# A change to a kernel

A Trainium2 kernel in Tile. Each change is traced through the code before it is run; then its result is given, and at the end why.

## The inputs

From the reference program:

~~~python
D_MODEL = 1024
BATCH = 1
SEQ = 256
DEPTH = 2
CHUNK = 64
PLE_DIM = 256
N_A_LAYERS = DEPTH // 2
N_B_LAYERS = DEPTH - N_A_LAYERS
N_DENSE = (DEPTH + 1) // 2
N_MOE = DEPTH // 2
RET_HEADS = 4
RET_QK_DIM = D_MODEL // RET_HEADS
RET_V_DIM = 2 * RET_QK_DIM
RET_QK_WIDTH = RET_HEADS * RET_QK_DIM
RET_V_WIDTH = RET_HEADS * RET_V_DIM
ROPE_BASE = 10000.0
ATT_HEADS = 16
ATT_HEAD_DIM = D_MODEL // ATT_HEADS
ATT_WIDTH = ATT_HEADS * ATT_HEAD_DIM
LEFT_CHUNKS = 8
BAND = (LEFT_CHUNKS + 1) * CHUNK
REL_CLIP = 256
N_REL = REL_CLIP + CHUNK
D_FF_DENSE = 2816
N_EXPERTS = 8
TOP_K = 2
D_FF_EXPERT = 3584
EPS = 1e-6
HEAD_DIM = 64
N_SB = 6
N_DSA = 6
N_IDX = 8
IDX_DIM = 64
TOPK_MAX = 256
N_HG = 4
HG_DK = 128
HG_DV = 64
D_FF = 4 * D_MODEL
ROPE_THETA = 500000.0
ROT_DIM = HEAD_DIM // 4
Q_BLOCK = 128
HG_CHUNK = 64
F_MIN = 1e-12
NEG = -1e30
W_SB = N_SB * HEAD_DIM
W_DSA = N_DSA * HEAD_DIM
W_HF = N_HG * HG_DK
W_HV = N_HG * HG_DV
IDX_SCALE = (IDX_DIM * N_IDX) ** -0.5
def setup_inputs(seed=0):
    out = dict(first_inputs(seed))
    for name, value in second_inputs(seed + 1).items():
        if name != "x":
            out[name + "_2"] = value
    return out
def setup_inputs(seed=0):
    import zlib
    import numpy as np
    out = dict(_drawn_inputs(seed))
    spreads = {}
    factors = {'norm_mix_2': 4.253,
     'qn_dsa_2': 8.0,
     'kn_dsa_2': 8.0,
     'hgrn_lb_2': 8.0,
     'hgrn_onorm_2': 8.0,
     'norm_mlp_2': 3.416}
    for name, (base, spread) in spreads.items():
        noise = np.random.default_rng([zlib.crc32(name.encode()), seed]).standard_normal(out[name].shape)
        drawn = base * np.exp(spread * noise) if base else spread * noise
        out[name] = __import__('jax').numpy.asarray(drawn.astype(out[name].dtype))
    for name, factor in factors.items():
        out[name] = (out[name] * factor).astype(out[name].dtype)
    return out
~~~

## The kernel

This version passes the check below. Parts that the changes do not touch are left out, as marked.

~~~python
# ... lines 1 to 4 stand in the diff
import concourse.tile as tile
from concourse import mybir
from concourse.bass_utils import run_bass_kernel_spmd
F32 = mybir.dt.float32
F32R = mybir.dt.float32r
BF = mybir.dt.bfloat16
I32 = mybir.dt.int32
AF = mybir.ActivationFunctionType
ALU = mybir.AluOpType
AX = mybir.AxisListType
PSUM = bass.MemoryType.PSUM
T, D, P = 256, 1024, 128
NB = T // P
KD = D // P
RH, RQK, RV = 4, 256, 512
FFD, FFE, NE, FF2 = 2816, 3584, 8, 4096
# ... lines 21 to 56 left out
    nj = FFD // P
# ... lines 58 to 76 left out
    nj = FFE // 256
# ... lines 78 to 107 left out
    nj = FF2 // 256
# ... lines 109 to 122 left out
    o, at = [], 0
# ... lines 124 to 132 left out
        at = 0
# ... lines 134 to 174 left out
class Stream:
# ... lines 176 to 184 left out
        self.raw, self.hl = {}, {}
# ... lines 186 to 200 left out
            t = pool.tile([P, 2048], F32, name="wraw")
# ... lines 202 to 205 left out
    def _split(self):
        i = self.n_hl
        _, c, _ = self.items[i]
        f = c.kt * c.n
        self.fill()
        hi = self.hl_pool.tile([P, 2048], F32R, name="whi")
        lo = self.hl_pool.tile([P, 2048], F32R, name="wlo")
# ... lines 213 to 216 left out
        self.hl[i] = tuple(x[:, :f].rearrange("p (k n) -> p k n", n=c.n) for x in (hi, lo))
        self.n_hl += 1
        self.fill()
    def get(self, key):
# ... lines 221 to 225 left out
        return self.hl.pop(i)
class Program:
    RAW, HL = 3, 3
# ... lines 229 to 236 stand in the diff
        mm(out, l[0], r[1], start=False, stop=False)
        mm(out, l[1], r[0], start=False, stop=stop)
    def split_psum(self, hi, lo, ps):
        self.nc.scalar.activation(hi, ps, AF.Copy)
        self.nc.vector.tensor_tensor(lo, ps, hi.bitcast(F32), op=ALU.subtract)
    def gain_row(self, ap, n=D, name="gain", pool=None):
        t = (pool or self.gains).tile([P, n], F32, name=name)
        self.nc.gpsimd.dma_start(t, bass.AP(tensor=ap.tensor, offset=ap.offset, ap=[[0, P], [1, n]]))
        return t
    def inv_rms(self, ss, n, scale=None, out=None):
# ... lines 247 to 260 left out
    def transposed(self, dst, src, b, kt):
        nc = self.nc
        for k0 in range(0, kt, 4):
            n = min(4, kt - k0)
            tp = self.bank("tp")
# ... lines 266 to 269 left out
    def xT_tiles(self):
        return (self.xt.tile([P, KD, T], F32R, name="xth"), self.xt.tile([P, KD, T], F32R, name="xtl"))
    def normed_T(self, h, gains, outs=None):
        outs = outs or [self.xT_tiles() for _ in gains]
        r = self.stat.tile([P, NB], F32, name="r")
        for b in range(NB):
            for n in range(2):
                sl = slice(n * 512, (n + 1) * 512)
                for g, o in zip(gains, outs):
                    xs = self.work.tile([P, 512], F32, name="xs", bufs=2)
                    self.nc.vector.tensor_tensor(xs, h[:, b, sl], g[:, sl], op=ALU.mult)
                    self.transposed([a[:, 4 * n:4 * n + 4] for a in o], xs, b, 4)
# ... lines 282 to 288 stand in the diff
        self.nc.scalar.activation(row, ps[:, :T], AF.Copy)
        return row
    def lin_tok(self, xT, keys, n, use, kts=4):
        ws = []
        for k in keys:
# ... lines 294 to 300 stand in the diff
                    self.mm3(ps[:, :n], [x[:, at, b * P:(b + 1) * P] for x in xT], [x[:, k, :] for x in w],
                             at == 0, at == total - 1)
                    at += 1
            use(b, ps[:, :n])
# ... lines 305 to 313 stand in the diff
                         [x[:, k, :] for x in xT], k == 0, k == KD - 1)
        return ps
    def accumulators(self):
        return [[self.bank("acc") for _ in range(2)] for _ in range(NB)]
    def down(self, acc, hT, keys, first, last, scale=None):
        ws = [self.w.get(k) for k in keys]
        rows = [[a[:, k, :] for a in w] for w in ws for k in range(w[0].shape[1])]
        for b in range(NB):
            xs = [[a[:, b * P:(b + 1) * P] for a in hT(k)] for k in range(len(rows))]
            order = [(n, k) for n in range(2) for k in range(len(rows))] if last else \
                [(n, k) for k in range(len(rows)) for n in range(2)]
            for n, k in order:
                self.mm3(acc[b][n], xs[k], [a[:, n * 512:(n + 1) * 512] for a in rows[k]],
                         first and k == 0, last and k == len(rows) - 1)
                if last and k == len(rows) - 1:
                    self.residual(b, n, acc[b][n], scale)
# ... lines 330 to 335 left out
    def at(self, name):
# ... lines 337 to 340 left out
    def run(self):
        tc, nc, io = self.tc, self.nc, self.io
        with ExitStack() as st, ExitStack() as self.later:
            pool = lambda name, bufs, **kw: st.enter_context(tc.tile_pool(name=name, bufs=bufs, **kw))
            raw_pool, hl_pool = pool("raw", self.RAW), pool("hl", self.HL)
# ... lines 346 to 352 stand in the diff
            self.h = self.keep.tile([P, NB, D], F32, name="h")
            self.ident = self.keep.tile([P, P], F32, name="ident")
            self.mhalf = self.keep.tile([P, 32], F32, name="mhalf")
# ... lines 356 to 367 left out
    def rotary_tables(self, pool, tmp, rt):
# ... lines 369 to 385 left out
        row = self.row_of(tmp, rt)
        for quarter, dst in ((0.0, s2), (0.25, c2)):
# ... lines 388 to 401 left out
            nc.vector.tensor_tensor(dst[:, 0, :], dst[:, 0, :], row, op=ALU.mult)
            nc.scalar.activation(dst[:, 1, :], dst[:, 0, :], AF.Copy, scale=-1.0 if dst is s2 else 1.0)
        return c2, s2
# ... lines 405 to 411 stand in the diff
            v = pool.tile([P, NB, RH, RV], F32, name="v")
            for n in range(RH):
                self.lin_tok(xT, [("v", n, 0), ("v", n, 4)], 512,
                             lambda b, ps: nc.scalar.activation(v[:, b, n, :], ps, AF.Copy, scale=r[:, b:b + 1]))
                if n == 0:
                    with tc.tile_pool(name="rot", bufs=1) as tmp:
                        c2, s2 = self.rotary_tables(pool, tmp, r)
            on = {}
            def rotated(key):
# ... lines 421 to 423 left out
                o = pool.tile([P, 2, T], F32, name=key[0] + "T", bufs=2)
                nc.vector.tensor_tensor(o, ps, c2, op=ALU.mult)
                for f in range(2):
# ... lines 427 to 433 stand in the diff
                                         start=f == 0, stop=f == 1)
                s = pool.tile([P, 384], F32, name="s", bufs=2)
                nc.vector.tensor_tensor(s, ps[:, :384], decay[:, h, :], op=ALU.mult)
# ... lines 437 to 443 stand in the diff
                    junk = self.work.tile([P, D], BF, name="junk")
                    ss = self.small.tile([P, 1], F32, name="ss")
                    nc.scalar.activation(junk[:, :RV], po, AF.Square, accum_out=ss)
                    rn = self.inv_rms(ss, 1, 1.0 / RV)
                    nc.vector.scalar_tensor_tensor(on[h][:, b, :], po, rn, gn, op0=ALU.mult, op1=ALU.mult)
            goT = {}
            def gated(h):
                goT[h] = (pool.tile([P, 4, T], F32R, name="goh", bufs=2), pool.tile([P, 4, T], F32R, name="gol", bufs=2))
                def use(b, ps):
                    sg = pool.tile([P, RV], F32, name="sg", bufs=2)
# ... lines 454 to 463 left out
            for h in range(RH):
# ... lines 465 to 467 left out
                if h:
                    acc = acc or self.accumulators()
# ... lines 470 to 473 left out
    def ple_up(self, l, tmp=None):
        nc, io = self.nc, self.io
        tmp = tmp or self.plep
        pl = tmp.tile([P, NB, 256], F32, name="pl")
        nc.gpsimd.dma_start(pl, io["p"][l, 0].rearrange("(b p) d -> p b d", p=P))
        pT = (tmp.tile([P, 2, T], F32R, name="pth", tag="yh"), tmp.tile([P, 2, T], F32R, name="ptl", tag="yl"))
        for b in range(NB):
            self.transposed(pT, pl[:, b, :], b, 2)
        pu = self.plep.tile([P, NB, D], F32, name="pu")
# ... lines 483 to 489 stand in the diff
                nc.scalar.activation(pu[:, b, n * 512:(n + 1) * 512], ps, AF.Copy)
        return pu
    def ple(self, l, pu):
        nc, io = self.nc, self.io
        g = self.gain_row(io["norm_ple"][l])
        (xT,), r = self.normed_T(self.h, [g])
        for n in range(2):
            def use(b, ps):
                sl = slice(n * 512, (n + 1) * 512)
                sg = self.work.tile([P, 512], F32, name="psg", tag="xs", bufs=2)
                nc.scalar.activation(sg, ps, AF.Sigmoid, scale=r[:, b:b + 1])
                nc.vector.tensor_tensor(sg, sg, pu[:, b, sl], op=ALU.mult)
                nc.vector.tensor_tensor(self.h[:, b, sl], self.h[:, b, sl], sg, op=ALU.add)
            self.lin_tok(xT, [("pg", l, n, 0), ("pg", l, n, 4)], 512, use)
# ... lines 504 to 541 stand in the diff
        bias = pool.tile([P, 4, 384], F32, name="bias", bufs=2)
        nc.gpsimd.dma_start(bias, self.io["rel_rows"][g])
# ... lines 544 to 550 stand in the diff
        nc.vector.scalar_tensor_tensor(s, ps[:, :384], 0.125, add, op0=ALU.mult, op1=ALU.add)
        nm = self.small.tile([P, 2], F32, name="nm")
# ... lines 553 to 559 stand in the diff
        nc.scalar.activation(eT, pt[:, :384], AF.Copy)
        nc.tensor.matmul(po[:, 0], eT[:, 0:128], v[0], start=True, stop=True)
        nc.tensor.matmul(po[:, 1], eT[:, 128:256], v[0], start=True, stop=False)
        nc.tensor.matmul(po[:, 1], eT[:, 256:384], v[1], start=False, stop=True)
    def attention_layer(self):
        nc, tc, io = self.nc, self.tc, self.io
        self.plep = self.later.enter_context(tc.tile_pool(name="ple1", bufs=1, side="right"))
        with tc.tile_pool(name="band", bufs=1) as pool:
# ... lines 568 to 580 stand in the diff
                    ps = self.lin_feat(x, (key, g))
                    t = pool.tile([P, 2, T], F32, name=key, bufs=4)
                    nc.vector.tensor_tensor(t, ps, row[:, None, :].to_broadcast([P, 2, T]), op=ALU.mult)
                    kq[key, g] = t
            def attend(g):
                kT, qT, bias = kq["bk", g], kq["bq", g], biases[g]
                po = self.bank("po").rearrange("p (b h d) -> p b h d", b=2, h=4)
                sums = self.small.tile([P, 2, 4], F32, name="sums")
# ... lines 589 to 620 stand in the diff
        wr = pool.tile([P, KD, NE], F32, name="wr")
        nc.gpsimd.dma_start(wr, io["w_router_t"])
        before = pool.tile([P, 2, P], F32, name="before")
        nc.gpsimd.dma_start(before, io["before"])
        g = self.gain_row(io["norm_ffn"][1])
# ... lines 626 to 634 left out
        for b in range(NB):
            for n in range(2):
                sl = slice(n * 512, (n + 1) * 512)
                nc.vector.tensor_tensor(xs[:, b, sl], self.h[:, b, sl], g[:, sl], op=ALU.mult)
                tp = self.bank("tp")
                for k in range(4):
                    c = n * 512 + k * P
# ... lines 642 to 648 stand in the diff
            nc.vector.max(m[:, b, :], lg[:, b, :])
# ... lines 650 to 652 left out
        for b in range(NB):
            nc.scalar.activation(self.xn[0][:, b, :], xs[:, b], AF.Copy, scale=r[:, b:b + 1])
            nc.vector.scalar_tensor_tensor(self.xn[1][:, b, :], xs[:, b], r[:, b:b + 1], self.xn[0][:, b, :].bitcast(F32),
# ... lines 656 to 662 stand in the diff
        for b in range(NB):
            nc.tensor.matmul(ps[:, 2, :], before[:, 1, :], sel[:, b, :], start=b == 0, stop=b == 1)
        slot = pool.tile([P, NB, NE], F32, name="slot")
        nc.vector.scalar_tensor_tensor(slot, ps[:, :2], 1.0, sel, op0=ALU.add, op1=ALU.mult)
        nc.vector.tensor_scalar(slot, slot, 1.0, None, op0=ALU.subtract)
        most = pool.tile([P, 1], F32, name="most")
        nc.vector.tensor_reduce(most, ps[:, 2, :], axis=AX.X, op=ALU.max)
        load = pool.tile([P, 1], I32, name="load")
# ... lines 671 to 678 left out
        gates = pool.tile([P, NB, NE], F32, name="gates")
        nc.vector.tensor_tensor(sel, sel, w[:, 2, :, None].to_broadcast([P, NB, NE]), op=ALU.mult)
        nc.vector.tensor_tensor(gates, first, w[:, 1, :, None].to_broadcast([P, NB, NE]), op=ALU.mult)
        nc.vector.tensor_tensor(gates, gates, sel, op=ALU.add)
        return gates, slot, load
    def experts(self, pool, gates, slot, iota, w, two):
        nc = self.nc
        pair = {}
        def gather(e2):
            oh = pool.tile([P, NB, 2, P], F32R, name="oh", bufs=two)
            for b in range(NB):
                nc.vector.tensor_tensor(oh[:, b], iota[:, None, :].to_broadcast([P, 2, P]),
                                        slot[:, b, 2 * e2:2 * e2 + 2, None].to_broadcast([P, 2, P]), op=ALU.is_equal)
            tp = self.bank("tp").rearrange("p (e t) -> p e t", e=2)
            for e in range(2):
                for b in range(NB):
                    nc.tensor.transpose(tp[:, e, b * P:(b + 1) * P], oh[:, b, e, :].bitcast(F32), self.ident)
            ohT = pool.tile([P, 2, T], F32R, name="ohT", bufs=two)
# ... lines 697 to 703 stand in the diff
                        for b in range(NB):
                            nc.tensor.matmul(ps[:, k, :], x[:, b, (2 * k2 + k) * P:(2 * k2 + k + 1) * P],
                                             oh[:, b].rearrange("p e s -> p (e s)"), start=at == 0, stop=at == 3)
                            at += 1
                ps = ps.rearrange("p k (e s) -> p k e s", e=2)
                self.split_psum(xg[0][:, 2 * k2:2 * k2 + 2], xg[1][:, 2 * k2:2 * k2 + 2], ps)
            pair[e2] = xg, ohT
        gather(0)
        nj = FFE // 256
        for e in range(NE):
            e2, ei = divmod(e, 2)
            xg, ohT = pair[e2]
            acc = [self.bank("acc") for _ in range(2)]
            hT = {}
            def down(j):
                wd = w.get(("ed", e, j))
                for k in range(2):
                    for n in range(2):
# ... lines 722 to 728 stand in the diff
                        self.mm3(ps, [a[:, k0 + k, ei, :] for a in xg], [a[:, k, :] for a in wu],
                                 k0 + k == 0, k0 + k == KD - 1)
                sg = pool.tile([P, 256], F32, name="sg", bufs=2)
                nc.scalar.activation(sg, ps[:, :256], AF.Silu)
                nc.vector.tensor_tensor(sg, sg, ps[:, 256:], op=ALU.mult)
                hT[j] = (pool.tile([P, 2, P], F32R, name="hh", bufs=2), pool.tile([P, 2, P], F32R, name="hl", bufs=2))
                tp = self.bank("tp")
                for k in range(2):
                    nc.tensor.transpose(tp[:, k * P:(k + 1) * P], sg[:, k * P:(k + 1) * P], self.ident)
                self.split_psum(*hT[j], tp[:, :256].rearrange("p (k s) -> p k s", k=2))
                if j:
                    down(j - 1)
                if j == nj // 2 and ei and e2 + 1 < NE // 2:
                    gather(e2 + 1)
            down(nj - 1)
            y = (pool.tile([P, 2, 512], F32R, name="yh"), pool.tile([P, 2, 512], F32R, name="yl"))
# ... lines 745 to 751 stand in the diff
                    nc.vector.scalar_tensor_tensor(s, ps, gates[:, b, e:e + 1], s, op0=ALU.mult, op1=ALU.add)
    def moe_layer(self):
        nc, tc, io = self.nc, self.tc, self.io
        with tc.tile_pool(name="route", bufs=1) as keep:
            iota = keep.tile([P, 2, P], F32, name="iota")
# ... lines 757 to 781 stand in the diff
        g = self.gain_row(io["norm_final"])
# ... lines 783 to 789 left out
        nc, io = self.nc, self.io
# ... lines 791 to 810 left out
    def hybrid(self, l):
        nc, tc, io = self.nc, self.tc, self.io
        if l == 0:
            self.consts = self.second_constants(self.later.enter_context(tc.tile_pool(name="c2", bufs=1, side="right")))
# ... lines 815 to 820 stand in the diff
            for n, j0, m in (("qn_dsa_2", 0, 6), ("kn_dsa_2", 6, 1)):
# ... lines 822 to 831 left out
            gates = {}
            def gate(i):
                gates[i] = mix.tile([P, NB, D], F32, name="gate", bufs=2)
                for n in range(2):
                    self.lin_tok(xT, [("hg", l, i, n, k) for k in (0, 4)], 512,
                                 lambda b, ps: nc.scalar.activation(gates[i][:, b, n * 512:(n + 1) * 512], ps, AF.Copy,
                                                                    scale=r[:, b:b + 1]))
            mixed = []
            def branch(i, kt, yT):
                nc.scalar.activation(gates[i], gates[i], AF.Sigmoid)
# ... lines 842 to 848 stand in the diff
                        s = gates[i][:, b, n * 512:(n + 1) * 512]
                        nc.vector.tensor_tensor(s, s, ps, op=ALU.mult)
                        if mixed:
                            m = mixed[0][:, b, n * 512:(n + 1) * 512]
                            nc.vector.tensor_tensor(m, m, s, op=ALU.add)
                if not mixed:
                    mixed.append(gates[i])
            with tc.tile_pool(name="dsa", bufs=1) as dsa:
                rT = dsa.tile([P, 9, T], F32, name="rT")
                self.index_inputs(l, dsa, rT, sv, iw, c["rope"])
                row = self.row_of(mix, r)
# ... lines 860 to 865 left out
            with tc.tile_pool(name="hg2", bufs=1) as hg2:
# ... lines 867 to 869 left out
                branch(0, 3, y0)
# ... lines 871 to 876 stand in the diff
            acc = self.accumulators()
            for i in range(2):
                self.down(acc, lambda at: [a[:, 2 * i + at, :] for a in mT], [("out", l, i)], i == 0, False)
            self.down(acc, lambda at: [a[:, 4 + at, :] for a in mT], [("out", l, i) for i in (2, 3)], False, True)
        return self.at(f"h{l}")
    def turned(self, rT, k0, src, n):
        nc = self.nc
        for b in range(NB):
            flat = src[:, b].rearrange("p h d -> p (h d)")
            for a in range(0, n, 4):
                m = min(4, n - a)
                tp = self.bank("tp")
# ... lines 889 to 925 left out
    def partial_rope(self, pool, rt, rope):
        nc = self.nc
        n = rt.shape[2]
        t = [pool.tile([P, NB, n, 16], F32, name=f"rt{i}", tag="t2", bufs=5) for i in range(2)]
        x = rt[:, :, :, 0:16]
        for i in range(2):
            nc.vector.tensor_tensor(t[i], x, rope[:, i, :, None, :].to_broadcast([P, NB, n, 16]), op=ALU.mult)
        nc.vector.tensor_tensor(rt[:, :, :, 0:8], t[0][:, :, :, 0:8], t[1][:, :, :, 8:16], op=ALU.subtract)
        nc.vector.tensor_tensor(rt[:, :, :, 8:16], t[0][:, :, :, 8:16], t[1][:, :, :, 0:8], op=ALU.add)
# ... lines 935 to 941 stand in the diff
    def select_keys(self, pool, rT, iw, causal):
# ... lines 943 to 945 left out
        sc = pool.tile([P, 384], F32, name="sc")
# ... lines 947 to 956 left out
        other = pool.tile([P, 384], F32, name="sc2")
# ... lines 958 to 967 left out
        for b in range(NB):
            nc.vector.tensor_tensor(madd[:, diag[b]], madd[:, diag[b]], causal, op=ALU.add)
        return madd
    def sparse_attention(self, pool, rT, madd, dv, out):
# ... lines 972 to 984 stand in the diff
                nc.vector.tensor_tensor(y[:, b, 192 * g:192 * g + 192].rearrange("p (h d) -> p h d", h=3), po[:, b],
                                        rec[:, b, :, None].to_broadcast([P, 3, 64]), op=ALU.mult)
# ... lines 987 to 1003 left out
    def stick_breaking(self, pool, q, k, v, c):
# ... lines 1005 to 1007 left out
        for f in range(3):
            banks = []
            a = pool.tile([P, 2, 384], F32, name="sa")
# ... lines 1011 to 1017 stand in the diff
                nc.scalar.activation(a[:, hh], ps[:, :384], AF.Abs)
                nc.vector.tensor_tensor(zm[:, hh], ps[:, :384], c["past_add"], op=ALU.add)
            nc.scalar.activation(a, a, AF.Exp, scale=-1.0)
            nc.scalar.activation(a, a, AF.Ln, bias=1.0)
            for hh in range(2):
# ... lines 1023 to 1036 stand in the diff
                nc.tensor.matmul(o[:, 0:128], vh[0], a[:, hh, 0:128], start=True, stop=True)
                nc.tensor.matmul(o[:, 128:256], vh[0], a[:, hh, 128:256], start=True, stop=False)
                nc.tensor.matmul(o[:, 128:256], vh[1], a[:, hh, 256:384], start=False, stop=True)
            self.split_psum(yT[0][:, f], yT[1][:, f], py[:, :T])
# ... lines 1041 to 1074 left out
    def hgrn(self, pool, keep, st, levels):
        nc = self.nc
        f, q, k, hv, og = st
        att = pool.tile([P, 4, NB, P], F32, name="att")
        far = pool.tile([P, 4, P], F32, name="far")
# ... lines 1080 to 1086 stand in the diff
                    nc.tensor.matmul(ps[:, h, b], k[:, hs.start + h, blk], q[:, hs.start + h, blk], start=True, stop=True)
            nc.vector.tensor_tensor(att[:, hs], ps, self.ident[:, None, None, :].to_broadcast([P, 2, NB, P]), op=ALU.mult)
            nc.vector.tensor_tensor(q[:, hs], q[:, hs], f[:, hs], op=ALU.mult)
            tots.append(f[:, hs])
        for n in range(7):
            w = 1 << n
# ... lines 1093 to 1099 stand in the diff
                        nc.tensor.matmul(ps[:, 2 * h + b], kh[:, h, b * P:(b + 1) * P], qs[:, h, b], start=True, stop=True)
                at = att[:, hs].rearrange("p h b (m a w) -> p (h b) m a w", a=2, w=w)[:, :, :, 1, :]
                mk = levels[:, n].rearrange("p (m w) -> p m w", w=w)[:, None].to_broadcast([P, 4, 64 // w, w])
                t2 = tot.rearrange("p h (m a) -> p (h m) a", a=2)
                qv = qh.rearrange("p h (m a w) -> p (h m) a w", a=2, w=w)[:, :, 1, :]
                kv = kh.rearrange("p h (m a w) -> p (h m) a w", a=2, w=w)[:, :, 0, :]
                nc.vector.tensor_tensor(qv, qv, t2[:, :, 0:1].to_broadcast([P, 2 * m, w]), op=ALU.mult)
                nc.vector.tensor_tensor(kv, kv, t2[:, :, 1:2].to_broadcast([P, 2 * m, w]), op=ALU.mult)
                nc.vector.copy_predicated(at, mk, ps.rearrange("p g (m w) -> p g m w", w=w))
                nt = pool.tile([P, 2, m], F32, name="tot", bufs=3)
# ... lines 1110 to 1120 stand in the diff
            nc.tensor.matmul(po[:, 1, h], att[:, h, 1], v[1], start=True, stop=False)
            nc.tensor.matmul(po[:, 1, h], far[:, h], v[0], start=False, stop=True)
        sq = self.work.tile([P, 8, 64], F32, name="sq", tag="xs", bufs=2)
        p3 = po.rearrange("p b h d -> p (b h) d")
# ... lines 1125 to 1130 left out
        yT = (keep.tile([P, 2, T], F32R, name="y2h", tag="f"), keep.tile([P, 2, T], F32R, name="y2l", tag="hv"))
        for b in range(NB):
            self.transposed(yT, og[:, b], b, 2)
# ... lines 1134 to 1140 stand in the diff
            nc.vector.tensor_tensor(r2, rms, rms, op=ALU.mult)
            nj = FF2 // 256
            hT = {}
            acc = None
            for j in range(nj):
# ... lines 1146 to 1152 left out
                hT[j] = (pool.tile([P, 2, T], F32R, name="hh"), pool.tile([P, 2, T], F32R, name="hl"))
                self.split_psum(*hT[j], r)
                if j:
                    acc = acc or self.accumulators()
# ... lines 1157 to 1163 left out
    at = np.clip(i - j, 1 - 64, 256) + 63
# ... lines 1165 to 1180 left out
    io = {}
# ... lines 1182 to 1184 left out
        io[k] = nc.dram_tensor(f"in_{k}_dram", a.shape, mybir.dt.from_np(a.dtype), kind="ExternalInput").ap()
# ... lines 1186 to 1190 left out
~~~

## The check

Each version is built for the chip and then run in the instruction-level simulator with its race detector on. The run must end, and the outputs must be finite and agree with the reference within bounds. A version can fail by a data race, a semaphore race, a deadlock, NaN or inf, wrong values, a read of memory that it has not written, or a refusal by the build. The simulator fills memory that was never written with NaN and refuses most reads of bytes that still belong to an earlier tile. Tile gives a tile its slot at its first write; tiles of one tag take their slots in the order in which the code first writes them, while other ready work may be reordered; a deadlock over slots is found when the kernel is built.

## Change 1, to the kernel above

~~~diff
--- before.py
+++ after.py
@@ -1,4 +1,4 @@
-from contextlib import ExitStack
+from contextlib import ExitStack, contextmanager
 import numpy as np
 import concourse.bacc as bacc
 import concourse.bass as bass
@@ -229,8 +229,16 @@
     def __init__(self, tc, io, stop=None, dump=None):
         self.tc, self.nc, self.io = tc, tc.nc, io
         self.stop, self.dump_ap = stop, dump
-    def bank(self, name="ps"):
-        return self.psum.tile([P, 512], F32, name=name, tag="ps")
+    def banks(self, **tags):
+        assert sum(tags.values()) <= 8
+        self.bank_tags = tags
+        return self.psum_pool(tags)
+    @contextmanager
+    def psum_pool(self, tags):
+        with self.tc.tile_pool(name="psum", bufs=1, space=PSUM) as self.psum:
+            yield
+    def bank(self, tag):
+        return self.psum.tile([P, 512], F32, name=tag, tag=tag, bufs=self.bank_tags[tag])
     def mm3(self, out, l, r, start, stop):
         mm = self.nc.tensor.matmul
         mm(out, l[0], r[0], start=start, stop=False)
@@ -282,7 +290,7 @@
             self.row_rms(h, b, r)
         return outs, r
     def row_of(self, pool, r):
-        ps = self.bank()
+        ps = self.bank("tp")
         for b in range(NB):
             self.nc.tensor.transpose(ps[:, b * P:(b + 1) * P], r[:, b:b + 1].to_broadcast([P, P]), self.ident)
         row = pool.tile([P, T], F32, name="rrow")
@@ -294,7 +302,7 @@
             ws.append(self.w.get(k))
         total = sum(w[0].shape[1] for w in ws)
         for b in range(NB):
-            ps = self.bank()
+            ps = self.bank("mm")
             at = 0
             for w in ws:
                 for k in range(w[0].shape[1]):
@@ -305,9 +313,9 @@
     def lin_feat(self, xT, key, apart=False):
         w = self.w.get(key)
         if apart:
-            ps = [self.bank()[:, :T] for _ in range(2)]
+            ps = [self.bank("mm")[:, :T] for _ in range(2)]
         else:
-            ps = self.bank().rearrange("p (f t) -> p f t", t=T)
+            ps = self.bank("mm").rearrange("p (f t) -> p f t", t=T)
         for f in range(2):
             for k in range(KD):
                 self.mm3(ps[f] if apart else ps[:, f, :], [x[:, k, f * P:(f + 1) * P] for x in w],
@@ -346,7 +354,6 @@
             self.keep, self.gains = pool("keep", 1), pool("gains", 1)
             self.xt, self.work, self.small = pool("xt", 1), pool("work", 1), pool("small", 4)
             self.stat = pool("stat", 2)
-            self.psum = pool("psum", 8, space=PSUM)
             self.w = Stream(self, [(io["w1"], plan_first()), (io["we"], sum((plan_expert(e) for e in range(NE)), [])),
                                    (io["w2"], plan_second())], self.RAW, self.HL,
                             raw_pool, hl_pool)
@@ -405,7 +412,7 @@
     def retention_layer(self):
         nc, tc, io = self.nc, self.tc, self.io
         g0 = self.gain_row(io["norm_mix"][0])
-        with tc.tile_pool(name="ret", bufs=1) as pool:
+        with tc.tile_pool(name="ret", bufs=1) as pool, self.banks(acc=4, mm=2, tp=1, ps=1):
             decay = pool.tile([P, RH, 384], F32, name="decay")
             nc.scalar.dma_start(decay, io["decay"])
             (xT,), r = self.normed_T(self.h, [g0])
@@ -427,7 +434,7 @@
                     nc.vector.tensor_tensor(o[:, f, :], o[:, f, :], a[:, 1 - f, :], op=ALU.add)
                 return o
             def retain(h, qT, kT):
-                ps = self.bank()
+                ps = self.bank("ps")
                 for (o0, o1), j, i0 in (((0, 256), 0, 0), ((256, 384), 1, 128)):
                     for f in range(2):
                         nc.tensor.matmul(ps[:, o0:o1], kT[:, f, j * P:(j + 1) * P], qT[:, f, i0:],
@@ -437,7 +444,7 @@
                 gn = self.gain_row(io["ret_gn"][0, h * RV:(h + 1) * RV], RV, "gn", pool)
                 on[h] = pool.tile([P, NB, RV], F32, name="on", bufs=2)
                 for b in range(NB):
-                    po = self.bank()
+                    po = self.bank("ps")
                     parts = [(0, 0)] if b == 0 else [(128, 0), (256, 1)]
                     for i, (c, j) in enumerate(parts):
                         nc.tensor.matmul(po, s[:, c:c + P], v[:, j, h, :], start=i == 0, stop=i == len(parts) - 1)
@@ -483,7 +490,7 @@
         w = self.w.get(("pu", l))
         for b in range(NB):
             for n in range(2):
-                ps = self.bank()
+                ps = self.bank("mm")
                 for k in range(2):
                     self.mm3(ps, [a[:, k, b * P:(b + 1) * P] for a in pT], [a[:, k, n * 512:(n + 1) * 512] for a in w],
                              k == 0, k == 1)
@@ -504,38 +511,40 @@
     def dense_layer(self):
         nc, tc, io = self.nc, self.tc, self.io
         with tc.tile_pool(name="ple0", bufs=1) as self.plep, tc.tile_pool(name="ffn", bufs=3) as pool:
-            g = self.gain_row(io["norm_ffn"][0])
-            (xT,), r = self.normed_T(self.h, [g])
-            pu = self.ple_up(0)
-            row = self.row_of(self.plep, r)
-            nj = FFD // P
-            hT = {}
-            acc = None
-            for j in range(nj):
-                ps = self.lin_feat(xT, ("du", j), j == 0)
-                if j % 2 == 0:
-                    hT[j // 2] = (pool.tile([P, 2, T], F32R, name="hh"), pool.tile([P, 2, T], F32R, name="hl"))
-                gu = pool.tile([P, 2, T], F32, name="gu")
-                if j == 0:
-                    for f in range(2):
-                        nc.vector.tensor_tensor(gu[:, f], ps[f], row, op=ALU.mult)
-                else:
-                    nc.vector.tensor_tensor(gu, ps, row[:, None, :].to_broadcast([P, 2, T]), op=ALU.mult)
-                sg = pool.tile([P, T], F32, name="sg")
-                nc.scalar.activation(sg, gu[:, 0, :], AF.Silu)
-                nc.vector.tensor_tensor(sg, sg, gu[:, 1, :], op=ALU.mult)
-                hi, lo = (a[:, j % 2, :] for a in hT[j // 2])
-                nc.scalar.activation(hi, sg, AF.Copy)
-                nc.vector.tensor_tensor(lo, sg, hi.bitcast(F32), op=ALU.subtract)
-                if j % 2 and j > 1:
-                    acc = acc or self.accumulators()
-                    i = j // 2 - 1
-                    self.down(acc, lambda at: [a[:, at, :] for a in hT[i]], [("dd", i)], i == 0, False)
-            i = nj // 2 - 1
-            self.down(acc, lambda at: [a[:, at, :] for a in hT[i]], [("dd", i)], False, True)
+            with self.banks(acc=4, mm=3, tp=1):
+                g = self.gain_row(io["norm_ffn"][0])
+                (xT,), r = self.normed_T(self.h, [g])
+                pu = self.ple_up(0)
+                row = self.row_of(self.plep, r)
+                nj = FFD // P
+                hT = {}
+                acc = None
+                for j in range(nj):
+                    ps = self.lin_feat(xT, ("du", j), j == 0)
+                    if j % 2 == 0:
+                        hT[j // 2] = (pool.tile([P, 2, T], F32R, name="hh"), pool.tile([P, 2, T], F32R, name="hl"))
+                    gu = pool.tile([P, 2, T], F32, name="gu")
+                    if j == 0:
+                        for f in range(2):
+                            nc.vector.tensor_tensor(gu[:, f], ps[f], row, op=ALU.mult)
+                    else:
+                        nc.vector.tensor_tensor(gu, ps, row[:, None, :].to_broadcast([P, 2, T]), op=ALU.mult)
+                    sg = pool.tile([P, T], F32, name="sg")
+                    nc.scalar.activation(sg, gu[:, 0, :], AF.Silu)
+                    nc.vector.tensor_tensor(sg, sg, gu[:, 1, :], op=ALU.mult)
+                    hi, lo = (a[:, j % 2, :] for a in hT[j // 2])
+                    nc.scalar.activation(hi, sg, AF.Copy)
+                    nc.vector.tensor_tensor(lo, sg, hi.bitcast(F32), op=ALU.subtract)
+                    if j % 2 and j > 1:
+                        acc = acc or self.accumulators()
+                        i = j // 2 - 1
+                        self.down(acc, lambda at: [a[:, at, :] for a in hT[i]], [("dd", i)], i == 0, False)
+                i = nj // 2 - 1
+                self.down(acc, lambda at: [a[:, at, :] for a in hT[i]], [("dd", i)], False, True)
             if self.at("b"):
                 return True
-            self.ple(0, pu)
+            with self.banks(mm=4, tp=4):
+                self.ple(0, pu)
         return self.at("c")
     def band_bias(self, pool, g):
         nc = self.nc
@@ -544,7 +553,7 @@
         nc.gpsimd.memset(bias[0:64, :, 64:128], NEG)
         nc.gpsimd.memset(bias[0:64, :, 320:384], NEG)
         return bias
-    def softmax_head(self, pool, ps, add, sums, v, po, **kw):
+    def softmax_head(self, pool, ps, add, sums, v, po, pt_tag, **kw):
         nc = self.nc
         kw = kw or {"bufs": 3}
         s = pool.tile([P, 384], F32, name="s", **kw)
@@ -553,7 +562,7 @@
         for b, sl in ((0, slice(0, 128)), (1, slice(128, 384))):
             nc.vector.tensor_reduce(nm[:, b:b + 1], s[:, sl], axis=AX.X, op=ALU.max, negate=True)
             nc.scalar.activation(s[:, sl], s[:, sl], AF.Exp, bias=nm[:, b:b + 1], accum_out=sums[:, b])
-        pt = self.bank()
+        pt = self.bank(pt_tag)
         for k in range(3):
             nc.tensor.transpose(pt[:, k * P:(k + 1) * P], s[:, k * P:(k + 1) * P], self.ident)
         eT = pool.tile([P, 384], F32, name="eT", **kw)
@@ -568,13 +577,14 @@
             gk, gq = self.gain_row(io["norm_kv"]), self.gain_row(io["norm_mix"][1], pool=pool)
             biases = [self.band_bias(pool, g) for g in range(2)]
             other = (pool.tile([P, KD, T], F32R, name="xth2"), pool.tile([P, KD, T], F32R, name="xtl2"))
-            (xkv, xq), r = self.normed_T(self.h, [gk, gq], [self.xT_tiles(), other])
-            v = pool.tile([P, NB, D], F32, name="v")
-            for n in range(2):
-                self.lin_tok(xkv, [("bv", n, 0), ("bv", n, 4)], 512,
-                             lambda b, ps: nc.scalar.activation(v[:, b, n * 512:(n + 1) * 512], ps, AF.Copy,
-                                                                scale=r[:, b:b + 1]))
-            row = self.row_of(pool, r)
+            with self.banks(mm=2, tp=1, sc=2, pt=1, po=2):
+                (xkv, xq), r = self.normed_T(self.h, [gk, gq], [self.xT_tiles(), other])
+                v = pool.tile([P, NB, D], F32, name="v")
+                for n in range(2):
+                    self.lin_tok(xkv, [("bv", n, 0), ("bv", n, 4)], 512,
+                                 lambda b, ps: nc.scalar.activation(v[:, b, n * 512:(n + 1) * 512], ps, AF.Copy,
+                                                                    scale=r[:, b:b + 1]))
+                row = self.row_of(pool, r)
             kq, oT = {}, {}
             def project(g):
                 for key, x in (("bk", xkv), ("bq", xq)):
@@ -589,32 +599,34 @@
                 for hh in range(4):
                     f, r0 = hh // 2, 64 * (hh % 2)
                     r = slice(r0, r0 + 64)
-                    ps = self.bank()
+                    ps = self.bank("sc")
                     nc.tensor.matmul(ps[:, 0:128], qT[r, f, 0:128], kT[r, f, 0:128], start=True, stop=True)
                     nc.tensor.matmul(ps[:, 128:384], qT[r, f, 128:256], kT[r, f, :], start=True, stop=True)
                     c = (4 * g + hh) * 64
                     self.softmax_head(pool, ps, bias[:, hh, :], sums[:, :, hh:hh + 1],
-                                      [v[:, b, c:c + 64] for b in range(NB)], po[:, :, hh, :])
+                                      [v[:, b, c:c + 64] for b in range(NB)], po[:, :, hh, :], "pt")
                 rec = self.small.tile([P, 2, 4], F32, name="rec")
                 nc.vector.reciprocal(rec, sums)
                 o = pool.tile([P, 2, 256], F32, name="o", bufs=2)
-                oT[g] = (pool.tile([P, 2, T], F32R, name="oTh", bufs=2), pool.tile([P, 2, T], F32R, name="oTl", bufs=2))
+                oT[g] = (pool.tile([P, 2, T], F32R, name="oTh", bufs=4), pool.tile([P, 2, T], F32R, name="oTl", bufs=4))
                 if g < 2:
                     biases.append(self.band_bias(pool, g + 2))
                 for b in range(NB):
                     nc.vector.tensor_tensor(o[:, b, :].rearrange("p (h d) -> p h d", h=4), po[:, b],
                                             rec[:, b, :, None].to_broadcast([P, 4, 64]), op=ALU.mult)
                     self.transposed(oT[g], o[:, b, :], b, 2)
-            for g in range(4):
-                project(g)
-                if g:
-                    attend(g - 1)
-            acc = None
-            for g in range(4):
-                if g == 0:
-                    attend(3)
-                acc = acc or self.accumulators()
-                self.down(acc, lambda at: [a[:, at, :] for a in oT[g]], [("ob", g)], g == 0, g == 3)
+            with self.banks(mm=2, tp=1, sc=2, pt=1, po=2):
+                for g in range(4):
+                    project(g)
+                    if g:
+                        attend(g - 1)
+            with self.banks(acc=4, tp=1, sc=1, pt=1, po=1):
+                acc = None
+                for g in range(4):
+                    if g == 0:
+                        attend(3)
+                    acc = acc or self.accumulators()
+                    self.down(acc, lambda at: [a[:, at, :] for a in oT[g]], [("ob", g)], g == 0, g == 3)
         return self.at("d")
     def router(self, pool):
         nc, io = self.nc, self.io
@@ -642,7 +654,7 @@
                     nc.tensor.transpose(tp[:, k * P:(k + 1) * P], xs[:, b, c:c + P], self.ident)
                 nc.scalar.activation(xnT[:, 4 * n:4 * n + 4, b * P:(b + 1) * P], tp.rearrange("p (k t) -> p k t", t=P), AF.Copy)
             self.row_rms(self.h, b, r)
-            ps = self.bank()
+            ps = self.bank("ps")
             for k in range(KD):
                 nc.tensor.matmul(ps[:, :NE], xnT[:, k, b * P:(b + 1) * P], wr[:, k, :], start=k == 0, stop=k == KD - 1)
             nc.vector.tensor_scalar(lg[:, b, :], ps[:, :NE], r[:, b:b + 1], None, op0=ALU.mult)
@@ -656,7 +668,7 @@
                                            op0=ALU.mult, op1=ALU.subtract)
         nc.vector.tensor_scalar(u, u, -3e38, None, op0=ALU.is_equal)
         first, sel = u[:, 0], u[:, 1]
-        ps = self.bank()[:, :3 * NE].rearrange("p (b e) -> p b e", e=NE)
+        ps = self.bank("ps")[:, :3 * NE].rearrange("p (b e) -> p b e", e=NE)
         nc.tensor.matmul(ps[:, 0, :], before[:, 0, :], sel[:, 0, :], start=True, stop=True)
         nc.tensor.matmul(ps[:, 1, :], before[:, 1, :], sel[:, 0, :], start=True, stop=False)
         nc.tensor.matmul(ps[:, 1, :], before[:, 0, :], sel[:, 1, :], start=False, stop=True)
@@ -697,7 +709,7 @@
             nc.scalar.activation(ohT, tp, AF.Copy)
             xg = (pool.tile([P, KD, 2, P], F32R, name="xgh", bufs=two), pool.tile([P, KD, 2, P], F32R, name="xgl", bufs=two))
             for k2 in range(KD // 2):
-                ps = self.bank().rearrange("p (k s) -> p k s", k=2)
+                ps = self.bank("ps").rearrange("p (k s) -> p k s", k=2)
                 for k in range(2):
                     at = 0
                     for x in self.xn:
@@ -722,7 +734,7 @@
                         self.mm3(acc[n], [a[:, k, :] for a in hT[j]], [a[:, k, n * 512:(n + 1) * 512] for a in wd],
                                  j == 0 and k == 0, j == nj - 1 and k == 1)
             for j in range(nj):
-                ps = self.bank()
+                ps = self.bank("mm")
                 for k0 in (0, 4):
                     wu = w.get(("eu", e, j, k0 * P))
                     for k in range(4):
@@ -745,7 +757,7 @@
             for n in range(2):
                 self.split_psum(y[0][:, n, :], y[1][:, n, :], acc[n])
                 for b in range(NB):
-                    ps = self.bank()
+                    ps = self.bank("ps")
                     for i in range(2):
                         nc.tensor.matmul(ps, ohT[:, ei, b * P:(b + 1) * P], y[i][:, n, :], start=i == 0, stop=i == 1)
                     s = self.h[:, b, n * 512:(n + 1) * 512]
@@ -757,25 +769,27 @@
             nc.gpsimd.dma_start(iota, io["iota"])
             with tc.tile_pool(name="moe", bufs=1) as pool, tc.tile_pool(name="raw3", bufs=4) as raw:
                 self.w.widen(raw, 4, ("ed", NE - 1, FFE // 256 - 1))
-                gates, slot, load = self.router(pool)
-                tiles = []
-                for t, n in ((gates, "gates_k"), (slot, "slot_k")):
-                    k = keep.tile([P, NB, NE], F32, name=n)
-                    nc.vector.tensor_copy(k, t)
-                    tiles.append(k)
-                gates, slot = tiles
-                self.pu1 = self.ple_up(1, pool)
-                most = nc.values_load(load[0:1, 0:1], min_val=0, max_val=T)
-                self.experts(pool, gates, slot, iota[:, 0, :], self.w, 2)
+                with self.banks(acc=4, mm=2, tp=1, ps=1):
+                    gates, slot, load = self.router(pool)
+                    tiles = []
+                    for t, n in ((gates, "gates_k"), (slot, "slot_k")):
+                        k = keep.tile([P, NB, NE], F32, name=n)
+                        nc.vector.tensor_copy(k, t)
+                        tiles.append(k)
+                    gates, slot = tiles
+                    self.pu1 = self.ple_up(1, pool)
+                    most = nc.values_load(load[0:1, 0:1], min_val=0, max_val=T)
+                    self.experts(pool, gates, slot, iota[:, 0, :], self.w, 2)
             with tc.If(most > P):
                 with tc.tile_pool(name="moe2", bufs=1) as pool, tc.tile_pool(name="raw2", bufs=2) as raw, \
-                        tc.tile_pool(name="hl2", bufs=2) as hl:
+                        tc.tile_pool(name="hl2", bufs=2) as hl, self.banks(acc=4, mm=2, tp=1, ps=1):
                     again = Stream(self, [(io["we"], sum((plan_expert(e) for e in range(NE)), []))], 2, 2, raw, hl)
                     self.experts(pool, gates, slot, iota[:, 1, :], again, 1)
         return self.at("e")
     def last_norm(self):
         nc, io = self.nc, self.io
-        self.ple(1, self.pu1)
+        with self.banks(mm=4, tp=4):
+            self.ple(1, self.pu1)
         if self.at("f"):
             return True
         self.later.close()
@@ -815,6 +829,9 @@
         c = self.consts
         with ExitStack() as st:
             pool = lambda name, **kw: st.enter_context(tc.tile_pool(name=name, bufs=1, **kw))
+            psum = ExitStack()
+            st.enter_context(psum)
+            psum.enter_context(self.banks(mm=2, tp=1, ds=3, sb=2))
             mix, hg, sb = pool("mix"), pool("hgin"), pool("sb", side="right")
             g = self.gain_row(io["norm_mix_2"][l])
             qkn = mix.tile([P, 7, 64], F32, name="qkn")
@@ -842,7 +859,7 @@
                 ws = [self.w.get(("br", l, i, k)) for k in range(0, kt, 2)]
                 for b in range(NB):
                     for n in range(2):
-                        ps = self.bank()
+                        ps = self.bank("mm")
                         for k in range(kt):
                             w = [a[:, k % 2, n * 512:(n + 1) * 512] for a in ws[k // 2]]
                             self.mm3(ps, [a[:, k, b * P:(b + 1) * P] for a in yT], w, k == 0, k == kt - 1)
@@ -871,6 +888,8 @@
                 branch(1, 3, y1)
                 gate(2)
                 branch(2, 2, y2)
+            psum.close()
+            psum.enter_context(self.banks(acc=4, tp=4))
             mT = self.xT_tiles()
             for b in range(NB):
                 self.transposed(mT, mixed[0][:, b, :], b, KD)
@@ -935,7 +954,7 @@
     def scores(self, rT, q, half, k):
         nc = self.nc
         r = slice(64 * half, 64 * half + 64)
-        ps = self.bank()
+        ps = self.bank("ds")
         nc.tensor.matmul(ps[:, 0:128], rT[r, q, 0:128], rT[r, k, 0:128], start=True, stop=True)
         nc.tensor.matmul(ps[:, 128:384], rT[r, q, 128:256], rT[r, k, :], start=True, stop=True)
         return ps
@@ -972,13 +991,13 @@
         nc = self.nc
         y = pool.tile([P, NB, 384], F32, name="y", tag="rti")
         for g in range(2):
-            po = self.bank("po")[:, :384].rearrange("p (b h d) -> p b h d", b=2, h=3)
+            po = self.bank("ds")[:, :384].rearrange("p (b h d) -> p b h d", b=2, h=3)
             sums = self.small.tile([P, 2, 3], F32, name="sums")
             for hh in range(3):
                 h = 3 * g + hh
                 ps = self.scores(rT, 5 + h // 2, h % 2, 8)
                 self.softmax_head(pool, ps, madd, sums[:, :, hh:hh + 1], [dv[:, b] for b in range(NB)], po[:, :, hh, :],
-                                  tag="t2", bufs=5)
+                                  "ds", tag="t2", bufs=5)
             rec = self.small.tile([P, 2, 3], F32, name="rec")
             nc.vector.reciprocal(rec, sums)
             for b in range(NB):
@@ -1011,7 +1030,7 @@
             zm = pool.tile([P, 2, 384], F32, name="zm")
             for hh in range(2):
                 r = slice(64 * hh, 64 * hh + 64)
-                ps = self.bank()
+                ps = self.bank("sb")
                 nc.tensor.matmul(ps[:, 0:256], k[r, f, 0:128], q[r, f, :], start=True, stop=True)
                 nc.tensor.matmul(ps[:, 256:384], k[r, f, 128:256], q[r, f, 128:256], start=True, stop=True)
                 banks.append(ps)
@@ -1023,14 +1042,14 @@
                 nc.vector.scalar_tensor_tensor(a[:, hh], banks[hh][:, :384], 0.0, a[:, hh], op0=ALU.max, op1=ALU.add)
             nc.vector.tensor_tensor(ends(a), ends(a), c["past"][:, None, None, :].to_broadcast([P, 2, 2, P]), op=ALU.mult)
             for hh in range(2):
-                ps = self.bank()
+                ps = self.bank("sb")
                 nc.tensor.matmul(ps[:, 0:128], c["later"][:, 0], a[:, hh, 0:128], start=True, stop=True)
                 nc.tensor.matmul(ps[:, 128:256], c["later"][:, 0], a[:, hh, 128:256], start=True, stop=False)
                 nc.tensor.matmul(ps[:, 128:256], c["later"][:, 1], a[:, hh, 256:384], start=False, stop=True)
                 nc.tensor.matmul(ps[:, 256:384], c["later"][:, 0], a[:, hh, 256:384], start=True, stop=True)
                 nc.vector.tensor_tensor(zm[:, hh], zm[:, hh], ps[:, :384], op=ALU.add)
             nc.scalar.activation(a, zm, AF.Exp)
-            py = self.bank("py")
+            py = self.bank("sb")
             for hh in range(2):
                 o = py[64 * hh:64 * hh + 64]
                 vh = [v[:, b, 64 * (2 * f + hh):64 * (2 * f + hh) + 64] for b in range(NB)]
@@ -1080,7 +1099,7 @@
         halves = (slice(0, 2), slice(2, 4))
         tots = []
         for hs in halves:
-            ps = self.bank().rearrange("p (h b t) -> p h b t", h=2, b=2)
+            ps = self.bank("tp").rearrange("p (h b t) -> p h b t", h=2, b=2)
             for h in range(2):
                 for b in range(NB):
                     blk = slice(b * P, (b + 1) * P)
@@ -1093,7 +1112,7 @@
             m = T // (2 * w)
             for i, hs in enumerate(halves):
                 qh, kh, tot = q[:, hs], k[:, hs], tots[i]
-                ps = self.bank()[:, :256].rearrange("p (g t) -> p g t", t=64)
+                ps = self.bank("tp")[:, :256].rearrange("p (g t) -> p g t", t=64)
                 qs = qh.rearrange("p h (b m a w) -> p h b m a w", b=NB, a=2, w=w)[:, :, :, :, 1, :]
                 for h in range(2):
                     for b in range(NB):
@@ -1110,11 +1129,11 @@
                 t2 = tot.rearrange("p h (m a) -> p h m a", a=2)
                 nc.vector.tensor_tensor(nt, t2[:, :, :, 0], t2[:, :, :, 1], op=ALU.mult)
                 tots[i] = nt
-        ps = self.bank().rearrange("p (h t) -> p h t", h=4)
+        ps = self.bank("tp").rearrange("p (h t) -> p h t", h=4)
         for h in range(4):
             nc.tensor.matmul(ps[:, h], k[:, h, 0:P], q[:, h, P:], start=True, stop=True)
         nc.scalar.activation(far, ps, AF.Copy)
-        po = self.bank("po").rearrange("p (b h d) -> p b h d", b=2, h=4)
+        po = self.bank("tp").rearrange("p (b h d) -> p b h d", b=2, h=4)
         for h in range(4):
             v = [hv[:, b, 64 * h:64 * h + 64] for b in range(NB)]
             nc.tensor.matmul(po[:, 0, h], att[:, h, 0], v[0], start=True, stop=True)
@@ -1134,7 +1153,7 @@
         return yT
     def mlp(self, l):
         nc, tc, io = self.nc, self.tc, self.io
-        with tc.tile_pool(name="mlp", bufs=3) as pool:
+        with tc.tile_pool(name="mlp", bufs=3) as pool, self.banks(acc=4, mm=3, tp=1):
             g = self.gain_row(io["norm_mlp_2"][l])
             (xT,), rms = self.normed_T(self.h, [g])
             r2 = self.stat.tile([P, NB], F32, name="r2")
~~~

### Trace

1. Hunks in order.
- Import: `contextmanager` added.
- `bank`: the pool of 8 slots under one tag `ps` becomes one PSUM pool per phase, with one tag per role. `bufs=self.bank_tags[tag]`, and the sum is asserted to be at most 8.
- `row_of` uses `tp`; `lin_tok` and `lin_feat` use `mm`; the global `self.psum` pool goes.
- Retention: acc 4, mm 2, tp 1, ps 1. `retain` uses `ps`.
- `ple_up` uses `mm`. Dense: acc 4, mm 3, tp 1, then mm 4, tp 4 for `ple`.
- `softmax_head` gains `pt_tag`. Attention has three phases, and `oTh`/`oTl` go from 2 to 4 slots.
- Router uses `ps`. Experts: gather's product and the final scatter use `ps`, the up product uses `mm`.
- MoE: acc 4, mm 2, tp 1, ps 1 for both passes. `last_norm`: mm 4, tp 4.
- Hybrid: mm 2, tp 1, ds 3, sb 2, then acc 4, tp 4. `branch` uses `mm`, scores `ds`, stick-breaking `sb`, hgrn `tp`. MLP: acc 4, mm 3, tp 1.

2. Helper. `banks` sets `bank_tags` when called, and every call is entered at once, so tags and pool agree. Each bank is [128, 512] F32, 2 KiB per partition, which is one bank in the Trainium skill's PSUM page. Every sum printed is 8: 4+2+1+1, 4+3+1, 4+4, 2+1+2+1+2, 4+1+1+1+1, 2+1+3+2. Capacity closes.

3. Retention. Does `ps=1` block? `retain` writes the score bank and reads it into `s`, then `po` is written, read by Square and by the multiply with `gn`, and freed. The order is strictly one after another. `lin_feat` for rotation uses `mm`, one tile per call. `accumulators` takes 4 `acc`, held to the last `down`. No tile of `ps` waits on a later `ps`. Closed.

4. Dense. At j = 0 `lin_feat(apart)` takes two `mm` of 3, and both are read by the `gu` multiply. At j = 1 a third slot serves. `acc` is separate. `normed_T` and `row_of` pass through the one `tp`, each evacuated by its own copy or split into tiles with no later-reader wait. The `ple` phase opens a new pool after the `residual` reads. Closed.

5. Attention. `oT` had 2 slots, yet `attend(2)` precedes `down` of group 0. With the accumulators now in a later pool, oT[2] would have waited on a `down` behind the pool boundary; 4 slots remove that wait. `po` is held over four heads, with `sc` and `pt` separate; per head `sc` is read into `s`, and `pt` into `eT`. The last phase needs one `po`, one `sc`, one `pt`, one `tp` for `attend(3)`. No cycle.

6. Space in attention, since 8 KiB is added. Band pool, in KiB: bk 8, bq 8, v 8, other 16, gq 4, bias 12, s and eT 9, o 4, oT 16, row 1, making 86. Outside: h 8, ident 0.5, gains 4, xt 16, work 6, raw 24, hl 48, pu at most 8, making 114.5. The sum is about 200.5 plus small tiles, against about 208 usable (the Trainium skill's SBUF page). Lines 356 to 367 are left out, so `keep` may hold a little more; no overflow is visible.

7. Experts, first pass, `two = 2`. At e = 1, j = 7 (`nj` = 14), `gather(1)` is issued. It writes `tp`, then `nc.scalar.activation(ohT, tp, AF.Copy)` fills the second `ohT` slot, which is free. `tp` is released and j = 8 goes on. At e = 3, `gather(2)` needs the slot of pair 0, whose last reader was e = 1's scatter, already behind. The pass closes.

8. Experts, second pass, `self.experts(pool, gates, slot, iota[:, 1, :], again, 1)` under `banks(acc=4, mm=2, tp=1, ps=1)`. Here `two = 1`, so `oh`, `ohT`, `xgh`, `xgl` have one slot each. Question: does `gather(1)` in the middle of expert 1 hold a bank that the rest of expert 1 needs?
- At e = 1, `e2` = 0, `ei` = 1, j = 7: j = 7's own `tp` is written and split before the gather in code order.
- `gather(1)` rewrites `oh`; the old `oh` was last read inside `gather(0)`, so this proceeds.
- Its `tp` is first written by `nc.tensor.transpose(tp[:, e, ...], oh[...])` and takes the only `tp` slot. Release needs the copy into the new `ohT`.
- The new `ohT` needs the one slot still held by pair 0's `ohT`. The last reader of that tile is `nc.tensor.matmul(ps, ohT[:, ei, ...], y[i][:, n, :], ...)` of e = 1, after `down(nj - 1)`.
- That matmul needs `y`, split from `acc`, which needs `down(7)` to `down(13)`; these need `hT[8]` to `hT[13]`.
- `hT[8]` is split from `tp = self.bank("tp")` of j = 8, the next tile of that tag, waiting for the gather's `tp`.

9. Can reordering break the ring? Tiles of one tag are first written in code order, so j = 8's `tp` cannot overtake the gather's. The gather cannot finish before old `ohT` is freed, and that needs j = 8 to 13. The ring is gather's `tp` → new `ohT` → old `ohT` release → scatter of e = 1 → `hT[13]` → j = 8's `tp` → gather's `tp`. Nothing in it depends on timing.

10. Why could the earlier version build it? With 8 slots under one tag, gather held its `tp` plus four product banks waiting on `xg`, and `acc` held two: 7 of 8. The eighth slot served each up product and then its transposes in turn. So the ring did not exist; giving `tp` a single slot creates it. The `ps` tag alone would not close a ring: gather's products wait for `xg`, whose last readers are the `mm` products of j = 13, before the scatter.

11. Does the runtime condition excuse it? `tc.If(most > P)` is traced and scheduled at build whatever `most` becomes, so its slots must be resolved then.

12. Remaining places. Sparse attention: `po`, `ps`, `pt` share `ds=3`; the write order ps, pt, po, ps, pt leaves two rotating slots while `po` is held. Stick-breaking: two banks are read by `scalar_tensor_tensor` before the next two `sb` are written, then `py` takes a freed one. hgrn's `tp` tiles are each read before the next is required. Hybrid swaps PSUM pools after `branch(2, 2, y2)`, whose bank readers precede. MLP's counts match dense. Lines 860 to 865 and 889 to 925 are left out.

13. Weighing: the space in step 6 is close but shows no overflow. The ring in steps 8 and 9 holds on every schedule and is met while slots are assigned at build. The forecast is that the build finds a deadlock over the single `tp` slot in the second expert pass.

Verdict before the run: it deadlocks (chance of passing: 5 in 100).

### Result

The version deadlocked.

~~~text
DeadlockException: Deadlock detected!
Tile oh_16266 (needed by I-16267, InstTensorTensor from kernel.py::702) is waiting for a slot of tag 'oh' (without tag= or offset=, a tile's tag is its name) of pool 'moe2' (bufs=1); all of that tag's slots are held by oh_14342.
Tile xgh_14352 (needed by I-14363, InstActivation from kernel.py::248) is waiting for a slot of tag 'xgh' (without tag= or offset=, a tile's tag is its name) of pool 'moe2' (bufs=1); all of that tag's slots are held by xgh_12854.
Tile ps_14365 (needed by I-14366, InstMatmult from kernel.py::717) is waiting for a slot of tag 'ps' (without tag= or offset=, a tile's tag is its name) of pool 'psum' (bufs=1); all of that tag's slots are held by ps_14354.
Tile ohT_14350 (needed by I-14351, InstActivation from kernel.py::709) is waiting for a slot of tag 'ohT' (without tag= or offset=, a tile's tag is its name) of pool 'moe2' (bufs=1); all of that tag's slots are held by ohT_12852.
Tile tp_14440 (needed by I-14441, InstMatmult from kernel.py::749) is waiting for a slot of tag 'tp' (without tag= or offset=, a tile's tag is its name) of pool 'psum' (bufs=1); all of that tag's slots are held by tp_14345.
Tile sg_14565 (needed by I-14566, InstActivation from kernel.py::744) is waiting for a slot of tag 'sg' (without tag= or offset=, a tile's tag is its name) of pool 'moe2' (bufs=2); all of that tag's slots are held by sg_14435, sg_14500.
Tile whi_14594 (needed by I-14596, InstActivation from kernel.py::214) is waiting for a slot of tag 'whi' (without tag= or offset=, a tile's tag is its name) of pool 'hl2' (bufs=2); all of that tag's slots are held by whi_14510, whi_14575.
Tile wraw_14598 (needed by I-14599, InstDMACopy from kernel.py::202) is waiting for a slot of tag 'wraw' (without tag= or offset=, a tile's tag is its name) of pool 'raw2' (bufs=2); all of that tag's slots are held by wraw_14551, wraw_14579.
[cut]
~~~

## Trying a fix

Steps 8 and 9 found this ring: `tp_14345` is the gather's bank, `ohT_14350` waits for `ohT_12852`, and `tp_14440` waits behind them. The second pass needs another `tp` slot; its `acc` can give one, since an expert holds two.

~~~diff
--- before.py
+++ after.py
@@ -783,5 +783,5 @@
             with tc.If(most > P):
                 with tc.tile_pool(name="moe2", bufs=1) as pool, tc.tile_pool(name="raw2", bufs=2) as raw, \
-                        tc.tile_pool(name="hl2", bufs=2) as hl, self.banks(acc=4, mm=2, tp=1, ps=1):
+                        tc.tile_pool(name="hl2", bufs=2) as hl, self.banks(acc=3, mm=2, tp=2, ps=1):
                     again = Stream(self, [(io["we"], sum((plan_expert(e) for e in range(NE)), []))], 2, 2, raw, hl)
                     self.experts(pool, gates, slot, iota[:, 1, :], again, 1)
~~~

With `tp=2` the gather keeps one bank while j = 8 to 13 take turns in the other, so expert 1 reaches its scatter and frees `ohT`. The single `ps` waits only for `xg`, freed by j = 13's products. Three `acc` cover the two per expert, and 3+2+2+1 is 8. The first pass keeps two gather slots. A fault in the hybrid phases, hidden until now, is the remaining risk; their printed counts close. Chance of passing: 85 in 100.

The patched version passed the check.

The patched version passed, so the second `tp` bank cures the deadlock for the check, adds no order to the gather and keeps its early place; it was not run on a chip. The run bears out the forecast that no fault in the hybrid phases stood behind the ring. Given up is one of four `acc` banks in the second pass, so two experts' accumulator pairs cannot both be live there. Taking that bank from `mm` instead was not tried.

## Why change 1 failed

The deciding rule is that tiles of one tag are first written in code order and a slot stays held until its last reader; the check's text states the ordering and the message shows the holders. Before the change the shared tag's eighth bank, left free by the gather and the accumulators, carried expert 1 on to its scatter. The second `tp` bank now does the same.

On a chip. The build stops while the instructions are being ordered, so no program exists and nothing reaches a chip.

The trace in hindsight. The forecast was right. Step 8 decided it, with step 9 showing that code order within `tp` forbids an escape; the message prints the same waits. Recounts agree: `nj` 14, gather at j = 7, seven of eight banks in step 10, 86 and 114.5 KiB in step 6. Step 10's remark on `ps` is borne out by the patched version, which keeps `ps=1` and passes. Step 6 rested on left-out lines 356 to 367, and step 12's hgrn claim partly on 1125 to 1130. The patched version's pass settles the space and remaining pool doubts for the simulator. Step 7's first pass is likewise settled, since the repair leaves it unchanged.

To carry over. When a shared PSUM tag is split into per-role tags, take each prefetch at its smallest buffer count: check whether all the slots of a tag can be held by tiles that wait, directly or through other tiles, on a tile whose last reader needs a later tile of that same tag.
